# Layer stack with linear recurrences, windowed attention and gated feed-forward blocks

A Trainium2 kernel in raw Bass, and a series of changes to it. Each change is traced through the code, then its result is given.

The program first queues all work in Python on five queues, V, A, G, T and D, and then emits each queue to its own engine. A queued entry carries the tokens (semaphore, count) that its engine waits for, and an entry queued by `put` with `inc` true raises its own queue's semaphore by one. Weight chunks are loaded into three `RAW` slots by D and, unless they are in `as_is`, copied to `WH` on A and completed by a subtraction into `WL` on V, so that T can form their products from high and low halves in eight PSUM banks handed out by `bank` and `give`. Residual updates in `add_x` and scalings in `scale_x` that write `X` also queue a `Square` on A into one of four `SQ` slots, which T sums with a ones matrix for the next `rms`. The flag `st["hold"]` makes `split_to` put its V subtraction aside in `held` until `release` queues it.

## The inputs

The reference program's inputs, by name, type and shape:

~~~text
x: float32 [1, 256, 1024]
mix_norm: float32 [2, 1024]
w_in: float32 [2, 1024, 6672]
dn_conv: float32 [2, 5, 1536]
dn_a_log: float32 [2, 2, 4]
dn_dt_bias: float32 [2, 2, 4]
dn_norm: float32 [2, 128]
hg_lb_logits: float32 [2, 2, 512]
hg_norm: float32 [2, 128]
w_branch_dn: float32 [2, 512, 1024]
w_branch_hg: float32 [2, 512, 1024]
w_out: float32 [2, 1024, 1024]
ffn_norm: float32 [2, 1024]
w_up: float32 [2, 1024, 5632]
ffn_conv: float32 [2, 3, 2816]
ffn_conv_bias: float32 [2, 2816]
w_down: float32 [2, 2816, 1024]
final_norm: float32 [1024]
norm_attn_2: float32 [2, 1024]
norm_ffn_2: float32 [2, 1024]
a_w_in_2: float32 [1, 1024, 2608]
a_cmp_pos_2: float32 [1, 2, 32, 64]
a_cmp_w1_2: float32 [1, 2, 2048, 256]
a_cmp_w2_2: float32 [1, 2, 256, 64]
a_w_out_2: float32 [1, 1024, 1024]
kv_norm_2: float32 [1024]
b_w_kv_2: float32 [1024, 256]
b_w_q_2: float32 [1, 1024, 1024]
b_sinks_2: float32 [1, 16]
b_w_out_2: float32 [1, 1024, 1024]
ffn_w_in_2: float32 [2, 1024, 5632]
ffn_conv_w_2: float32 [2, 3, 5632]
ffn_conv_b_2: float32 [2, 5632]
ffn_w_out_2: float32 [2, 2816, 1024]
final_norm_2: float32 [1024]
~~~

## The kernel

This version passes the check below. Parts that the changes do not touch are left out, as marked.

~~~python
import numpy as np
from contextlib import ExitStack
import concourse.bass as bass
from concourse import mybir
F = mybir.dt.float32
R = mybir.dt.float32r
U8 = mybir.dt.uint8
ALU = mybir.AluOpType
ACT = mybir.ActivationFunctionType
AX = mybir.AxisListType.X
NEG = -1e30
EPS = 1e-6
NRAW = 3
NWS = 3
DFF_T = 22
def par_layout():
    at, n = {}, 0
    for name, w in [("mix_norm", 16), ("ffn_norm", 16), ("final_norm", 8), ("norm_attn_2", 16),
                    ("norm_ffn_2", 16), ("kv_norm_2", 8), ("final_norm_2", 8), ("dn_conv", 120),
                    ("dn_norm", 2), ("hg_norm", 2), ("lb", 16), ("ffn_conv", 132), ("ffn_conv_bias", 44),
                    ("ffn_conv_w_2", 264), ("ffn_conv_b_2", 88), ("a_log", 16), ("dt_bias", 16),
                    ("sinks", 16), ("pe_k", 16), ("pe_v", 16)]:
        at[name] = n
        n += w
    return at, n
CN = {n: i * 128 for i, n in enumerate(
    ["ident", "TU", "TL", "MF", "MZ", "MB", "MP", "ROT"])}
CN_COS, CN_SIN = 8 * 128, 8 * 128 + 256
CN_CC, CN_CS = 8 * 128 + 512, 8 * 128 + 527
CN_CM, CN_CV = 8 * 128 + 542, 8 * 128 + 542 + 32
CN_W = CN_CV + 32
class Sem:
    def __init__(self, handle):
        self.h, self.n = handle, 0
class Queue:
    def __init__(self, sem):
        self.s, self.items = Sem(sem), []
    def put(self, fn, *deps, inc=True):
        if inc:
            self.s.n += 1
        self.items.append((deps, fn, (self.s.h, 1) if inc else None))
        return (self.s, self.s.n)
    def dma(self, fn, sem, *deps):
        sem.n += 16
        self.items.append((deps, fn, (sem.h, 16)))
        return (sem, sem.n)
    def now(self):
        return (self.s, self.s.n)
    def emit(self, eng):
# ... lines 50 to 67 left out
def program(nc, a, stop=None, tap=None):
    P_AT, P_W = par_layout()
    ctx = ExitStack()
    with ctx:
        def sb(name, w, dt=F):
            return ctx.enter_context(nc.sbuf_tensor(name, [128, w], dt))
        def new_sem(name):
            return ctx.enter_context(nc.semaphore(name))
        WH, WL = sb("WH", NWS * 2048, R), sb("WL", NWS * 2048, R)
        RAW = sb("RAW", NRAW * 2048)
        XH, XL = sb("XH", 2048, R), sb("XL", 2048, R)
        X = sb("X", 2048)
        C = sb("C", CN_W)
        PR = sb("PR", P_W)
        MK = sb("MK", 21 * 128, U8)
        M16 = sb("M16", 3 * 128, mybir.dt.bfloat16)
        id16, mb16, mp16 = (M16[:, 128 * j:128 * j + 128] for j in range(3))
        SM = sb("SM", 512)
        ONES = sb("ONES", 128)
        SB = sb("SB", 13312)
        with nc.sbuf_tensor("SA", [128, 11280], F) as SA:
            pass
        INH, INL = sb("INH", 22 * 256, R), sb("INL", 22 * 256, R)
        PS = [ctx.enter_context(nc.psum_tensor(f"PS{i}", [128, 512], F)) for i in range(8)]
        V, A, G, T, D = (Queue(new_sem(n)) for n in ("s_v", "s_a", "s_g", "s_t", "s_d"))
# ... lines 93 to 99 left out
        def par(name, i=0, n=1):
            return PR[:, P_AT[name] + i:P_AT[name] + i + n]
        def cn(name, w=128):
            return C[:, CN[name]:CN[name] + w]
        ident, ones = cn("ident"), ONES[:, :]
        def v3(x, n):
            return x.rearrange("p (a b) -> p a b", a=n)
        def fence():
            return [V.now(), A.now(), G.now(), T.now()]
        def tt(out, x, y, op, *deps, q=V):
            return q.put(lambda e: e.tensor_tensor(out, x, y, op), *deps)
        def ts(out, x, s1, s2, op0, op1=None, *deps, q=V):
            if op1 is None:
                return q.put(lambda e: e.tensor_scalar(out, x, s1, None, op0), *deps)
            return q.put(lambda e: e.tensor_scalar(out, x, s1, s2, op0, op1), *deps)
        def stt(out, x, s, y, op0, op1, *deps):
            return V.put(lambda e: e.scalar_tensor_tensor(out=out, in0=x, scalar=s, in1=y, op0=op0, op1=op1), *deps)
        def cp(out, x, *deps, q=V):
            if q is A:
                return A.put(lambda e: e.copy(out, x), *deps)
            return q.put(lambda e: e.tensor_copy(out, x), *deps)
        def act(out, x, f, *deps, bias=0.0, scale=1.0, acc=None):
            if acc is not None:
                return A.put(lambda e: e.activation(out, x, f, bias=bias, scale=scale, accum_out=acc), *deps)
            return A.put(lambda e: e.activation(out, x, f, bias=bias, scale=scale), *deps)
        def tables(name):
            A.put(lambda e: e.preload_act_table_set(name), inc=False)
        def mm(out, l, r, start, stop, *deps, inc=False):
            return T.put(lambda e: e.matmul(out, l, r, start=start, stop=stop, skip_group_check=True), *deps, inc=inc)
        def tr(out, x, *deps, inc=False, k=128):
            return T.put(lambda e: e.transpose(out, x, ident[0:k, 0:k]), *deps, inc=inc)
        free = [(i, None) for i in range(8)]
        def bank():
            i, deps = free.pop(0)
            return i, PS[i], deps
        def give(i, *deps):
            free.append((i, list(deps)))
        plan = []
        def mix_plan(l):
# ... lines 139 to 147 left out
        def ffn_plan(up, down):
            for c in range(11):
                plan.append((up[c], 2048))
                plan.append((up[11 + c], 2048))
            for c in range(11):
                plan.append((down[c], 2048))
# ... lines 154 to 157 left out
        for c in [4, 5, 6, 7, "w0", 8, "w1", 9, "w2", 10, "w3", 0, 1, 2, 3]:
            if c in ("w0", "w1", "w2", "w3"):
                as_is.add(len(plan))
                plan.append((a["cmp_w1"][int(c[1])], 2048))
            else:
# ... lines 163 to 171 left out
        ffn_plan(a["f2_in1"], a["f2_out1"])
        st = {"load": 0, "split": 0, "use": 0, "pair": 0, "hold": False}
        held = []
        loaded, halves, read_at, pe_read, pair_of, chunk_of = {}, {}, {}, {}, {}, {}
        def load_to(c):
            while st["load"] <= min(c, len(plan) - 1):
                i = st["load"]
                if i >= NRAW and i - NRAW not in read_at:
                    return
                src, w = plan[i]
                s = i % NRAW
                loaded[i] = D.dma(lambda e, o=RAW[:, s * 2048:s * 2048 + w], r=src: e.dma_start(o, r),
                                  s_raw[s], read_at.get(i - NRAW))
                st["load"] += 1
        def split_to(c):
            while st["split"] <= min(c, len(plan) - 1):
                i = st["split"]
                st["split"] += 1
                load_to(i)
                if i in as_is:
                    load_to(i + NRAW)
                    continue
                w = plan[i][1]
                n = pair_of[i] = st["pair"]
                chunk_of[n] = i
                st["pair"] += 1
                raw = RAW[:, (i % NRAW) * 2048:(i % NRAW) * 2048 + w]
                h = WH[:, (n % NWS) * 2048:(n % NWS) * 2048 + w]
                lo = WL[:, (n % NWS) * 2048:(n % NWS) * 2048 + w]
                war = pe_read[chunk_of[n - NWS]] if n >= NWS else None
                t1 = A.put(lambda e, o=h, r=raw: e.copy(o, r), loaded[i], war)
                def low(i=i, lo=lo, raw=raw, h=h, t1=t1, war=war):
                    t2 = V.put(lambda e: e.tensor_tensor(lo, raw, h.bitcast(F), ALU.subtract), t1, loaded[i], war)
                    halves[i] = [t1, t2]
                    read_at[i] = [t1, t2]
                    load_to(i + NRAW)
                if st["hold"]:
                    held.append(low)
                else:
                    low()
        def release():
            for low in held:
                low()
            held.clear()
            st["hold"] = False
        def chunk(ahead=NWS - 1):
            i = st["use"]
            st["use"] += 1
            split_to(i + ahead)
            s = (pair_of[i] % NWS) * 2048
            return i, WH[:, s:s + plan[i][1]], WL[:, s:s + plan[i][1]], halves[i]
        def chunk_as_is():
            i = st["use"]
            st["use"] += 1
            split_to(i + NWS - 1)
            s = (i % NRAW) * 2048
            return i, RAW[:, s:s + plan[i][1]], loaded[i]
        def done(i, tok):
            if i in as_is:
                read_at[i] = [tok]
                load_to(st["split"] - 1 + NRAW)
            else:
                pe_read[i] = [tok]
        def split_act(src, hi, lo, *deps):
            t1 = A.put(lambda e: e.copy(hi, src), *deps)
            return [t1, V.put(lambda e: e.tensor_tensor(lo, src, hi.bitcast(F), ALU.subtract), t1, *deps)]
        def tri(out, pairs, deps, inc_last, kdeps=None):
            n = len(pairs)
            tok = None
            for k, (lh, ll, rh, rl) in enumerate(pairs):
# ... lines 242 to 247 left out
        def feat(nk, xh, xl, xdeps, width=256, xo=0):
            i, wh, wl, wd = chunk()
            out = []
            n = width // 128
            for g in range(0, n, 2):
                b, ps, bd = bank()
                for k in range(nk):
                    x = slice((xo + k) * 256, (xo + k) * 256 + 256)
                    for j in range(2):
                        s = slice(k * width + (g + j) * 128, k * width + (g + j) * 128 + 128)
                        o = ps[:, j * 256:j * 256 + 256]
                        mm(o, wh[:, s], xh[:, x], k == 0 and j == 0, False, wd, bd, xdeps[xo + k])
                        mm(o, wh[:, s], xl[:, x], False, False)
                        tok = mm(o, wl[:, s], xh[:, x], False, k == nk - 1, inc=k == nk - 1 and j == 1)
                out.append((b, ps, tok))
            done(i, tok)
            return out
# ... lines 265 to 276 left out
        def narrow(nk, xh, xl, xdeps, width, buf, *war):
# ... lines 278 to 287 left out
            return t
        def turned(width, buf, dep):
            b, ps, bd = bank()
            for j in range(2):
                tok = tr(ps[:, j * width:j * width + width], buf[:, j * 128:j * 128 + 128], dep, bd, inc=j == 1, k=width)
            return b, v3(ps[:, 0:2 * width], 2), tok
        MKF = SB[:, 4096:6784]
# ... lines 295 to 300 left out
        t_mkf = D.dma(lambda e: e.dma_start(MKF, a["mk"]), s_mk)
        eps = SM[:, 0:1]
        LB = SM[:, 8:24]
        OML = SM[:, 24:40]
        t_eps = V.put(lambda e: e.memset(eps, EPS))
        t_one = V.put(lambda e: e.memset(ones, 1.0))
        for q in (V, A):
            q.items.append(([t_par], lambda e: None, None))
        tables("natural_log_exp_and_others")
        def masks():
            for q in (V, A, T):
                q.items.append(([t_cn], lambda e: None, None))
            t = V.put(lambda e: e.tensor_copy(MK[:, :], MKF), t_mkf)
            for j, n in enumerate(("ident", "MB", "MP")):
                t = V.put(lambda e, j=j, n=n: e.tensor_copy(M16[:, 128 * j:128 * j + 128], cn(n)))
            return t
        rs = SM[:, 256:512]
        SQ = [SB[:, 512 * n:512 * n + 512] for n in range(4)]
        nrm = {}
        def sq_start():
            nrm["bank"] = bank()
            nrm["free"] = fence()
            nrm["n"] = 0
            nrm["pend"] = []
        def sq_add(xs, dep):
            n = nrm["n"]
            t = act(SQ[n], X[:, xs], ACT.Square, dep, nrm["free"])
            nrm["pend"].append((n, t))
            nrm["n"] += 1
        def sq_flush():
            b, ps, bd = nrm["bank"]
            for n, t in nrm["pend"]:
                sq = SQ[n]
                mm(ps[:, 0:256], ones, sq[:, 0:256], n == 0, False, t, bd)
                nrm["tok"] = mm(ps[:, 0:256], ones, sq[:, 256:512], False, n == 3, inc=n == 3)
            nrm["pend"] = []
        def rms():
            sq_flush()
            b, ps, bd = nrm["bank"]
            t = act(rs, ps[:, 0:256], ACT.Ln, nrm["tok"], t_eps, V.now(), bias=eps, scale=1.0 / 1024)
            give(b, t)
            return act(rs, rs, ACT.Exp, t, scale=-0.5)
        def normed(wname, wi, t_rs, xdeps, war, war_hn=None):
            hn = SB[:, 2048:4096]
            sl = [slice(k * 256, k * 256 + 256) for k in range(8)]
            th, tl = [], []
            def low(k):
                tl.append(V.put(lambda e: e.tensor_tensor(XL[:, sl[k]], hn[:, sl[k]], XH[:, sl[k]].bitcast(F),
                                                          ALU.subtract), th[k], war))
            for k in range(8):
                t1 = stt(hn[:, sl[k]], X[:, sl[k]], par(wname, wi * 8 + k), rs, ALU.mult, ALU.mult, t_rs, xdeps, war_hn or war)
                th.append(A.put(lambda e, k=k: e.copy(XH[:, sl[k]], hn[:, sl[k]]), t1, war))
                if k:
                    low(k - 1)
                if k == 3 and st["use"] == 0:
                    split_to(1)
            low(7)
            return [[x, y] for x, y in zip(th, tl)]
        def norm(wname, wi, xdeps):
            war = [T.now(), V.now(), A.now()]
            t = rms()
            return normed(wname, wi, t, xdeps, war)
        def add_x(outs, f0, half=False):
            toks = []
            for n, (b, ps, tok) in enumerate(outs):
                s = slice((f0 + 2 * n) * 256, (f0 + 2 * n) * 256 + 512)
                if half:
                    t = stt(X[:, s], ps[:, :], 0.5, X[:, s], ALU.mult, ALU.add, tok)
                else:
                    t = tt(X[:, s], X[:, s], ps[:, :], ALU.add, tok)
                give(b, t)
                toks.append(t)
                sq_add(s, t)
            return toks
        def project(xdeps, half=False):
            tx = []
            sq_start()
            for c in range(4):
                st["hold"] = True
                r = feat(8, XH, XL, xdeps)
                sq_flush()
                tx += add_x(r, 2 * c, half)
                release()
            return tx
        q_, k_, vt = SA[:, 0:1024], SA[:, 1024:2048], SA[:, 2048:3072]
        it, hq = SA[:, 3072:4096], SA[:, 4096:5120]
        bb = SA[:, 5120:5120 + 8 * 258].rearrange("p (c t) -> p c t", c=8)
        kk_ = SA[:, 7184:9232]
        vf = SA[:, 9232:10256]
        ZR = [SA[:, 9232:10256], SA[:, 10256:11280], SA[:, 0:1024]]
        ATd, ATc, QKT = SB[:, 0:2048], SB[:, 2048:3072], SB[:, 3072:6144]
        XI, XT = SB[:, 6144:8192], SB[:, 8192:10240]
        YBs = [SB[:, 10240:10752], SB[:, 10752:11264], SA[:, 1024:1536], SA[:, 1536:2048]]
        att = SB[:, 11264:13312]
        def lower_bounds():
            lb = PR[:, P_AT["lb"]:P_AT["lb"] + 16]
            w = SM[:, 136:200]
            m, e, s = w[:, 0:8], w[:, 8:24], w[:, 24:32]
# ... lines 399 to 401 left out
            t = act(e, e, ACT.Exp, tj)
            t = tt(s, e[:, 0:8], e[:, 8:16], ALU.add, t)
            t = V.put(lambda e_: e_.reciprocal(s, s), t)
            for j in range(2):
                tj = tt(e[:, 8 * j:8 * j + 8], e[:, 8 * j:8 * j + 8], s, ALU.mult, t)
            t = tt(w[:, 32:40], e[:, 0:8], e[:, 8:16], ALU.add, tj)
            tt(LB[:, 0:8], e[:, 0:8], e[:, 0:8], ALU.subtract, t)
            t = tt(LB[:, 8:16], w[:, 32:40], e[:, 0:8], ALU.subtract, t)
            t = ts(LB, LB, 0.0, 1.0, ALU.max, ALU.min, t)
            return ts(OML, LB, -1.0, 1.0, ALU.mult, ALU.add, t)
        lbs = []
        def mixer(l, xdeps):
# ... lines 414 to 419 left out
            def finish():
                c, cv, dst, tl = late.pop(0)
                t_qkv.append(act(dst, cv, ACT.Silu, tl, f0))
                if c < 4:
                    sx = slice(c * 512, c * 512 + 512)
                    ssq.append(act(XT[:, sx], qk[:, sx], ACT.Square, t_qkv[c], f0))
            def norms(ns):
                for n in ns:
                    b, ps, bd = bank()
                    nb.append((b, ps, mm(ps[:, :], ones, XT[:, n * 512:n * 512 + 512], True, True, ssq[n], bd, inc=True)))
            for c in range(6):
                (b, ps, tok), = feat(8, XH, XL, xh)
# ... lines 432 to 438 left out
                for sh in (0, 1, 3, 4):
                    o = sh - 2
                    lo, hi = max(0, -o), min(256, 256 - o)
                    for h in range(2):
                        w = par("dn_conv", l * 60 + sh * 12 + 2 * c + h)
                        out = cv[:, h * 256 + lo:h * 256 + hi]
                        tl[h] = stt(out, ps[:, h * 256 + lo + o:h * 256 + hi + o], w, out, ALU.mult, ALU.add, tl[h])
                give(b, tl[0], tl[1])
                if c:
# ... lines 448 to 475 left out
            nea = sg[:, 96:104]
            t1 = act(w1, pv[:, :, 0:8], ACT.Exp, tok, f0, scale=-1.0)
            t1 = ts(w1, w1, 1.0, None, ALU.add, None, t1)
            t1 = V.put(lambda e: e.reciprocal(beta, w1), t1)
            t_beta = ts(nbeta, beta, -1.0, None, ALU.mult, None, t1)
            dtb = par("dt_bias", l * 8, 8).unsqueeze(1).to_broadcast([128, 2, 8])
            t2 = tt(w2, pv[:, :, 8:16], dtb, ALU.add, tok, f0)
            give(b, t1, t2)
            t1 = ts(w1, w2, -1.0, None, ALU.mult, None, t2, t_beta)
            t1 = tt(w1, w1, w2, ALU.min, t1)
            t1 = act(w1, w1, ACT.Exp, t1)
            t1 = act(w1, w1, ACT.Ln, t1, bias=1.0)
            t1 = stt(w2, w2, 0.0, w1, ALU.max, ALU.add, t1)
            t3 = act(nea, par("a_log", l * 8, 8), ACT.Exp, f0)
            t3 = ts(nea, nea, -1.0, None, ALU.mult, None, t3)
# ... lines 491 to 494 left out
            mm(gcp[:, 0, 0:4], cn("TU"), g[:, 0, 0:4], True, True, t_g, bd)
            mm(gcp[:, 1, 0:4], ones, g[:, 0, 0:4], True, False)
            mm(gcp[:, 1, 0:4], cn("TU"), g[:, 1, 0:4], False, True)
            mm(gcp[:, 1, 4:8], cn("TL"), g[:, 1, 4:8], True, True)
            mm(gcp[:, 0, 4:8], ones, g[:, 1, 4:8], True, False)
            tok = mm(gcp[:, 0, 4:8], cn("TL"), g[:, 0, 4:8], False, True, inc=True)
            t_gc = cp(gc, gcp, tok)
# ... lines 502 to 507 left out
            for n in (0, 2, 1, 3):
                b, ps, tok = nb[n]
                sx = slice(n * 512, n * 512 + 512)
                t = act(rq[:, sx], ps[:, :], ACT.Ln, tok, t_eps, f0, bias=eps)
                give(b, t)
                tr1[n] = act(rq[:, sx], rq[:, sx], ACT.Exp, t, scale=-0.5)
            t_k = []
            zb = V.put(lambda e: e.memset(bb[:, :, 0:1], 0.0), f0)
            HT = [[SB[:, 6144 + 512 * (3 * n + m):6656 + 512 * (3 * n + m)] for m in range(3)] for n in range(1)]
            HT.append([SB[:, 7680:8192], SB[:, 10240:10752], SB[:, 10752:11264]])
            def forget(c, r):
# ... lines 519 to 523 left out
                def logs():
                    te = act(E_, E_, ACT.Exp, t)
                    t1 = act(L1, E_, ACT.Ln, te, war, bias=1.0)
                    for j in range(2):
                        i = 2 * c + j
                        s1 = slice(j * 256, j * 256 + 256)
                        t2 = act(L2[:, s1], E_[:, s1], ACT.Ln, te, war, t_lb, bias=1.0, scale=LB[:, l * 8 + i:l * 8 + i + 1])
                    return t1, t2
                def rest(t1, t2):
                    t3 = tt(L2, L2, L1, ALU.subtract, t2, t1)
                    tr_ = act(L1, L1, ACT.Exp, t3, scale=-1.0)
                    for j in range(2):
                        i = 2 * c + j
                        s1 = slice(j * 256, j * 256 + 256)
                        V.put(lambda e, i=i, s1=s1: e.tensor_tensor_scan(
                            bb[:, i, 1:257], onesrow, L2[:, s1], 0.0, ALU.mult, ALU.add), t3, f0, zb)
                    for j in range(2):
                        i = 2 * c + j
                        s1 = slice(j * 256, j * 256 + 256)
                        t_k.append(stt(kk_[:, i * 256:i * 256 + 256], E_[:, s1], OML[:, l * 8 + i:l * 8 + i + 1],
                                       L1[:, s1], ALU.mult, ALU.mult, tr_, f0))
                return logs, rest
            logs, rest = forget(0, r0)
            lg = logs()
            tq, tk = [], []
            def unit(n):
                sx, sk = slice(n * 512, n * 512 + 512), slice(1024 + n * 512, 1536 + n * 512)
                tq.append(stt(q_[:, sx], q_[:, sx], 128.0 ** -0.5, rq[:, sx], ALU.mult, ALU.mult, tr1[n]))
                tk.append(tt(k_[:, sx], k_[:, sx], rq[:, sk], ALU.mult, tr1[n + 2]))
            unit(0)
            unit(1)
            rest(*lg)
            t_vt = []
            for j in range(2):
                b, ps, bd = bank()
                for h in range(4):
                    tok = tr(ps[:, h * 128:h * 128 + 128], vf[:, h * 256 + j * 128:h * 256 + j * 128 + 128], t_qkv[4:], bd, inc=h == 3)
                t = cp(vt[:, j * 512:j * 512 + 512], ps[:, :], tok, f0, q=A)
                give(b, t)
                t_vt.append(t)
            t_vf = tok
            Dm = [att[:, 384 * n:384 * n + 384] for n in range(4)]
            dfree = [[tq, tk]] * 4
            ATdv = ATd.rearrange("p (d j h n) -> p d j h n", d=2, j=2, h=4)
            ATcv = ATc.rearrange("p (d h n) -> p d h n", d=2, h=4)
            QKv = QKT.rearrange("p (d h n) -> p d h n", d=2, h=4)
            f1 = [V.now(), A.now()]
            def dn_setup(h, between):
                bg, pg, bgd = bank()
                bq, pq, bqd = bank()
                for s in range(2):
                    ks = k_[:, h * 256 + s * 128:h * 256 + s * 128 + 128]
                    mm(pg[:, s * 256:s * 256 + 256], ks, k_[:, h * 256:h * 256 + 256], True, True, tk[h // 2], bgd)
                    tgq = mm(pq[:, s * 256:s * 256 + 256], ks, q_[:, h * 256:h * 256 + 256], True, True, tq[h // 2], bqd, inc=s == 1)
                rows = []
                for d in range(2):
                    c = 4 * d + h
                    b, ps, bd = bank()
                    x, o, tri_, lo, hi = (0, 1, "TU", slice(0, 128), slice(128, 256)) if d == 0 else \
                        (1, 0, "TL", slice(128, 256), slice(0, 128))
                    mm(ps[:, lo], gB[:, x, c], cn(tri_), True, True, t_gB, bd)
                    mm(ps[:, hi], gB[:, x, c], ones, True, False)
                    rows.append((b, ps, mm(ps[:, hi], gB[:, o, c], cn(tri_), False, True, inc=True)))
                tes = []
                for d in range(2):
                    c = 4 * d + h
                    b, ps, tok = rows[d]
                    dm, df = Dm[c % 2 + 2 * d], dfree[c % 2 + 2 * d]
                    main, minor = (0, 1) if d == 0 else (1, 0)
                    m0 = C[:, CN["MF"]:CN["MF"] + 256] if d == 0 else C[:, CN["MZ"]:CN["MZ"] + 256]
                    m1 = cn("MF") if d == 0 else cn("MB")
                    ms = slice(128, 256) if d == 0 else slice(0, 128)
                    t1 = stt(dm[:, 0:256], ps[:, 0:256], gc[:, main, c:c + 1], m0, ALU.subtract, ALU.min, tok, t_gc, *df)
                    t2 = stt(dm[:, 256:384], ps[:, ms], gc[:, minor, c:c + 1], m1, ALU.subtract, ALU.min, t_gc)
                    give(b, t1, t2)
                    tes.append(act(dm, dm, ACT.Exp, t2, t1))
                lg = between()
                for d in range(2):
                    c = 4 * d + h
                    dm, te = Dm[c % 2 + 2 * d], tes[d]
                    main, minor = (0, 1) if d == 0 else (1, 0)
                    dg, cr = (slice(0, 128), slice(128, 256)) if d == 0 else (slice(128, 256), slice(0, 128))
                    go = main * 256
                    gm = minor * 256 + (128 if d == 0 else 0)
                    nb, bt = nbeta[:, main, c:c + 1], beta[:, main, c:c + 1]
                    nb1, bt1 = nbeta[:, minor, c:c + 1], beta[:, minor, c:c + 1]
                    stt(ATdv[:, d, main, h], pg[:, go + dg.start:go + dg.stop], nb, dm[:, dg], ALU.mult, ALU.mult, te, tgq, t_beta, f1)
                    stt(ATcv[:, d, h], pg[:, go + cr.start:go + cr.stop], nb, dm[:, cr], ALU.mult, ALU.mult)
                    stt(ATdv[:, d, minor, h], pg[:, gm:gm + 128], nb1, dm[:, 256:384], ALU.mult, ALU.mult)
                    stt(QKv[:, d, h, 0:256], pq[:, go:go + 256], bt, dm[:, 0:256], ALU.mult, ALU.mult)
                    t4 = stt(QKv[:, d, h, 256:384], pq[:, gm:gm + 128], bt1, dm[:, 256:384], ALU.mult, ALU.mult)
                    dfree[c % 2 + 2 * d] = [t4]
                give(bg, V.now())
                give(bq, V.now())
                return lg
            t_it = []
            def it_chunk(c):
                b, ps, tok = tokm(8, XH, XL, xh)
                t = cp(v3(it, 2)[:, :, c * 256:c * 256 + 256], v3(ps[:, :], 2), tok, f0, q=A)
                give(b, t)
                t_it.append(t)
            rn = r1
            for h in range(4):
                logs, rest = forget(h + 1, rn) if h < 3 else (None, None)
                def between():
                    st["hold"] = True
                    r = feat(8, XH, XL, xh) if h < 2 else it_chunk(h - 2)
                    st["hold"] = False
                    return r, logs() if logs else None
                rn, lg = dn_setup(h, between)
                release()
                if rest:
                    rest(*lg)
            t_bb = V.now()
            t_at = V.now()
            MKv = MK[:, :].rearrange("p (k l n) -> p k l n", k=3, l=7)
            XIv, XTv = (x.rearrange("p (g h n) -> p g h n", g=4, h=4) for x in (XI, XT))
            ATg = ATd.rearrange("p (g h n) -> p g h n", g=4, h=4)
            YBv = [y.rearrange("p (h n) -> p h n", h=4) for y in YBs]
            attv = att.rearrange("p (h s t) -> p h s t", h=4, s=2)
            f2 = fence()
            idb = ident.unsqueeze(1).to_broadcast([128, 16, 128])
            ti = cp(v3(XI, 16), idb, f2)
            ti2 = cp(v3(XT, 16), idb, f2, q=A)
            t_x = [[ti, ti2] for _ in range(4)]
            def mask(kind, lv):
                return MKv[:, kind, lv].unsqueeze(1).to_broadcast([128, 4, 128])
            def cpred(out, m, data, *deps):
                return V.put(lambda e: e.copy_predicated(out, m, data), *deps)
            def place(out, ps, kind, lv, tok, *deps):
                if lv < 5 or (kind == 2 and lv == 5):
                    return cpred(out, mask(kind, lv), ps, tok, *deps)
                B = 2 << lv
# ... lines 657 to 672 left out
            def dn_y(g4, lv):
                b, ps, bd = bank()
                for h in range(4):
                    tok = mm(ps[:, h * 128:h * 128 + 128], ATg[:, g4, h], XIv[:, g4, h], True, True, t_x[g4], bd, inc=h == 3)
                ty = cp(YBv[g4], v3(ps[:, :], 4), tok, ylast[g4], f2, q=A)
                give(b, ty)
                return ty
# ... lines 680 to 698 left out
            def cut(x, B):
                return x.rearrange("p (h n b) -> p h n b", h=4, b=B)
            def hg_exp(n):
                if n >= len(items):
                    return
                kind, lv = items[n]
                z = ZR[n % 3]
                B = 2 << lv
# ... lines 707 to 716 left out
            def hg_mul(n):
                if n >= len(items):
                    return
                kind, lv = items[n]
# ... lines 721 to 724 left out
                B = 2 << lv
# ... lines 726 to 748 left out
            def hg_step(n):
                hg_mm(n)
                hg_exp(n + 2)
                hg_mul(n + 1)
# ... lines 753 to 793 left out
            W = ATd.rearrange("p (d j h n) -> p d j h n", d=2, j=2, h=4)
            TM = [YBv[0], YBv[1]]
# ... lines 796 to 800 left out
            def zproj(c):
                (b, ps, tok), = feat(8, XH, XL, xh)
                t = cp(zg[:, c * 512:c * 512 + 512], ps[:, :], tok, f3, q=A)
                give(b, t)
                t_z.append(t)
            def o_hg(p):
# ... lines 807 to 814 left out
                t_o.append(t)
            def w_solve(d, j, rhs, dep):
                b, ps, bd = bank()
                for h in range(4):
                    tok = mm(ps[:, h * 128:h * 128 + 128], XTv[:, 2 * d + j, h], rhs[:, h], True, True, dep, t_x[2 * d + j], bd, inc=h == 3)
                tw[d, j] = cp(W[:, d, j], v3(ps[:, :], 4), tok, f3, q=A)
                give(b, tw[d, j])
# ... lines 822 to 852 left out
            sqo = att
            t_sq = [act(sqo[:, s], O[:, s], ACT.Square, t_o, T.now()) for s in (slice(1024, 2048), slice(0, 1024))]
            zproj(2)
            t_r = [None] * 4
            for c in (2, 3, 0, 1):
                s = slice(c * 512, c * 512 + 512)
                b, ps, bd = bank()
                tok = mm(ps[:, :], ones, sqo[:, s], True, True, t_sq[0 if c > 1 else 1], bd, inc=True)
                t = act(rr[:, s], ps[:, :], ACT.Ln, tok, t_eps, f3, tw[1, 0], tw[0, 1], bias=eps, scale=1.0 / 128)
                give(b, t)
                t_r[c] = act(rr[:, s], rr[:, s], ACT.Exp, t, scale=-0.5)
            zproj(3)
            tables("silu_and_others")
# ... lines 866 to 869 left out
            for c in range(8):
                (b, ps, tok), = feat(8, XH, XL, xh)
                if c < 4:
# ... lines 873 to 877 left out
                    t_y += split_act(O[:, s], INH[:, s], INL[:, s], t, t_or, f3)
                t = act(gt[c // 4][:, (c % 4) * 512:(c % 4) * 512 + 512], ps[:, :], ACT.Tanh, tok, t_or, scale=0.5)
                give(b, t)
                t_gt.append(t)
            xfree = [T.now()]
            tmp = [SB[:, 4096:4608], SB[:, 4608:5120]]
            tmpf = [t_or, t_or]
            t_mg = []
            for c in range(2):
                r1 = feat(4, INH, INL, [t_y] * 8, width=512)
                tas = []
                for n in range(2):
                    s = slice((4 * c + 2 * n) * 256, (4 * c + 2 * n) * 256 + 512)
                    b1, p1, k1 = r1[n]
                    tas.append(stt(gt[0][:, s], gt[0][:, s], 1.0, p1[:, :], ALU.add, ALU.mult, t_gt, k1))
                    give(b1, tas[n])
                r2 = feat(4, INH, INL, [t_y] * 8, width=512, xo=4)
                hs = []
                for n in range(2):
                    s = slice((4 * c + 2 * n) * 256, (4 * c + 2 * n) * 256 + 512)
                    b2, p2, k2 = r2[n]
                    tb = stt(gt[1][:, s], gt[1][:, s], 1.0, p2[:, :], ALU.add, ALU.mult, t_gt, k2)
                    give(b2, tb)
                    td = tt(tmp[n], gt[0][:, s], gt[1][:, s], ALU.add, tas[n], tb, tmpf[n])
                    hs.append((td, A.put(lambda e, s=s, n=n: e.copy(XH[:, s], tmp[n]), td, xfree)))
                for n in range(2):
                    s = slice((4 * c + 2 * n) * 256, (4 * c + 2 * n) * 256 + 512)
                    r = [hs[n][1], tt(XL[:, s], tmp[n], XH[:, s].bitcast(F), ALU.subtract, *hs[n], xfree)]
                    tmpf[n] = r
                    t_mg += [r, r]
            tx = project(t_mg, half=True)
            tables("natural_log_exp_and_others")
            return tx
        onesrow = ONES[:, 0:1].to_broadcast([128, 256])
        def down(t_in):
            banks = [bank() for _ in range(4)]
            sq_start()
            for c in range(11):
                st["hold"] = c == 10
                i, wh, wl, wd = chunk()
                order = [(kk, f) for kk in range(2) for f in range(8)] if c < 10 else \
                    [(kk, f) for f in range(8) for kk in range(2)]
                for kk, f in order:
                    k = 2 * c + kk
                    xs = slice(k * 256, k * 256 + 256)
                    ws = slice(kk * 1024 + f * 128, kk * 1024 + f * 128 + 128)
                    _, ps, bd = banks[f // 2][:3]
                    o = ps[:, (f % 2) * 256:(f % 2) * 256 + 256]
                    first = k == 0 and f % 2 == 0
                    mm(o, wh[:, ws], INH[:, xs], first, False, wd, bd if k == 0 else None, t_in[k])
                    mm(o, wh[:, ws], INL[:, xs], False, False)
                    last = k == 21
                    tok = mm(o, wl[:, ws], INH[:, xs], False, last, inc=(f == 7 and kk == 1) or (last and f % 2 == 1))
                    if last and f % 2 == 1:
                        banks[f // 2] = banks[f // 2] + (tok,)
                done(i, tok)
            tx = add_x([(b, ps, tok) for b, ps, _, tok in banks], 0)
            release()
            return tx
        def conv_bank(out, ps, offs, ws, biases, deps, war):
            for h in range(2):
                t = act(out[:, h * 256:h * 256 + 256], ps[:, h * 256:h * 256 + 256], ACT.Identity, deps, war,
                        bias=biases[h], scale=ws[h][0])
            toks = [t, t]
            for n in (1, 2):
                o = offs[n]
                lo, hi = max(0, -o), min(256, 256 - o)
                for h in range(2):
                    b = h * 256
                    toks[h] = stt(out[:, b + lo:b + hi], ps[:, b + lo + o:b + hi + o], ws[h][n],
                                  out[:, b + lo:b + hi], ALU.mult, ALU.add, toks[h])
            return toks
        def ffn1(l, xdeps):
            xh = norm("ffn_norm", l, xdeps)
# ... lines 952 to 956 left out
            for c in range(11):
                (bg, pg, kg), = feat(8, XH, XL, xh)
                (bu, pu, ku), = feat(8, XH, XL, xh)
                if c == 10:
                    split_to(st["use"] + 2)
                w = bufs[c % 3]
                fs = (2 * c, 2 * c + 1)
# ... lines 964 to 976 left out
        def ffn2(l, xdeps):
# ... lines 978 to 984 left out
            def gate():
                c, w, t, tu = late.pop(0)
                t = tt(w[:, 1024:1536], w[:, 1024:1536], w[:, 512:1024], ALU.mult, t, tu)
                s = slice(c * 512, c * 512 + 512)
                r = split_act(w[:, 1024:1536], INH[:, s], INL[:, s], t, f0)
                bfree[c % 3] = [r]
                t_in[2 * c] = t_in[2 * c + 1] = r
            for c in range(11):
                (ba, pa, ka), = feat(8, XH, XL, xh)
                (bu, pu, ku), = feat(8, XH, XL, xh)
                if c == 10:
                    split_to(st["use"] + 2)
                w = bufs[c % 3]
                tl = []
# ... lines 999 to 1006 left out
                late.append((c, w, t, tl[2:]))
                if c:
                    gate()
            gate()
            tables("natural_log_exp_and_others")
            return down(t_in)
        def scale_x(wname, xdeps, dst=X):
            t = rms()
            toks = []
            if dst is X:
                sq_start()
            for k in range(8):
                s = slice(k * 256, k * 256 + 256)
                toks.append(stt(dst[:, s], X[:, s], par(wname, k), rs, ALU.mult, ALU.mult, t, xdeps))
                if dst is X and k % 2:
                    sq_add(slice(k * 256 - 256, k * 256 + 256), toks[-2:])
            return toks
        COS, SIN = C[:, CN_COS:CN_COS + 256], C[:, CN_SIN:CN_SIN + 256]
        def rope_tile(out, src, plain, rot, cs, sn, tmp, deps, war, n=256):
            b, ps, bd = bank()
            if plain is not None:
                mm(ps[:, 0:n], plain, src, True, True, bd, *deps)
            tok = mm(ps[:, 256:256 + n], rot, src, True, True, bd, *deps, inc=True)
            t1 = tt(tmp, ps[:, 256:256 + n], sn, ALU.mult, tok, *war)
            t2 = tt(out, ps[:, 0:n] if plain is not None else src, cs, ALU.mult, tok, *war)
            give(b, t1, t2)
            return tt(out, out, tmp, ALU.add, t1, t2)
        Q = SA[:, 0:2048]
        KS = SA[:, 2048:3072]
        KW = SA[:, 3072:4096]
        VS = SA[:, 4096:5120]
        VW = SA[:, 5120:6144]
        KCX, VCX = SA[:, 6144:7168 + 128], SA[:, 7296:8448]
        RAWQ = SB[:, 4096:6144]
        TMP = SB[:, 6144:7168]
        def rope_q(c, t, f0, tq):
            for i in (2 * c, 2 * c + 1):
                tq.append(rope_tile(Q[:, i * 256:i * 256 + 256], RAWQ[:, i * 256:i * 256 + 256], None, cn("ROT"),
                                    COS, SIN, TMP[:, (i % 2) * 256:(i % 2) * 256 + 256], [t], [f0, tq[i - 2] if i > 1 else None]))
        def nsa(xdeps):
# ... lines 1047 to 1050 left out
            CD = SA[:, 8960:9472]
# ... lines 1052 to 1062 left out
            CX = [SA[:, 6144:6144 + 960], SA[:, 7168:7168 + 960]]
            t_cx = [[], []]
            def cmp_in(n, raw, tk):
                pe = par("pe_k" if n == 0 else "pe_v", 0, 16).unsqueeze(2).to_broadcast([128, 16, 15])
                cx = CX[n].rearrange("p (q c) -> p q c", q=16)
                for g in range(4):
                    b, ps, bd = bank()
                    tok = mm(ps[:, 0:256], (d0, d1)[g % 2], raw[:, (g // 2) * 256:(g // 2) * 256 + 256], True, True, tk, t_cd, bd, inc=True)
                    pv = ps[:, 0:256].rearrange("p (i q) -> p q i", q=16)
                    t1 = tt(cx[0:64, :, g * 15:g * 15 + 15], pv[0:64, :, 0:15], pe[0:64], ALU.add, tok, f0)
                    t2 = tt(cx[64:128, :, g * 15:g * 15 + 15], pv[64:128, :, 1:16], pe[64:128], ALU.add, tok, f0)
                    give(b, t1, t2)
                    t_cx[n] += [t1, t2]
            hid = SB[:, 10240:10240 + 240]
            kcr, KCc, tmpc = SB[:, 10720:10780], SB[:, 10784:10844], SB[:, 10848:10908]
            HT_ = [SB[0:60, 11424 + 256 * n:11680 + 256 * n] for n in range(2)]
            KC = SB[:, 11936:12064]
            KCv = KC.rearrange("p (g r n) -> p g r n", g=4, r=2)
            t_kc0 = V.put(lambda e: e.memset(KC, 0.0), f0)
            VC = SB[:, 10912:11424]
# ... lines 1083 to 1096 left out
            def hidden_turn(n):
                b, ps, bd = bank()
                for hd in range(2):
                    tok = tr(ps[:, hd * 60:hd * 60 + 60], HT_[n][:, hd * 128:hd * 128 + 128], t_ht[n], bd, inc=hd == 1, k=60)
                t_hid.append(cp(hid[:, n * 120:n * 120 + 120], ps[:, 0:120], tok, f0))
                give(b, t_hid[n])
# ... lines 1103 to 1140 left out
            def q_chunk(c):
                (b, ps, tok), = feat(8, XH, XL, xh)
                t = cp(RAWQ[:, c * 512:c * 512 + 512], ps[:, :], tok, f0, q=A)
                give(b, t)
                traw.append(t)
# ... lines 1146 to 1177 left out
            PC = SA[:, 8448:8448 + 512]
# ... lines 1179 to 1219 left out
        def att_loop(items, Q, kvs, grp, PBs, PTs, sts, fs, tq, tks, tvs, gl, t_gl, pcv, VC, t_VC, t_pc, extra):
# ... lines 1221 to 1237 left out
            def soft(i):
# ... lines 1239 to 1242 left out
                P = PBs[i % 4]
# ... lines 1244 to 1261 left out
            def turn(i):
                h, j = items[i]
                P = PBs[i % 4]
                PT = PTs[i % 3]
# ... lines 1266 to 1279 left out
            def av(i):
# ... lines 1281 to 1283 left out
                PT = PTs[i % 3]
# ... lines 1285 to 1319 left out
        def swa(xdeps):
# ... lines 1321 to 1325 left out
            CD = SA[:, 8960:9472]
# ... lines 1327 to 1377 left out
            for i in range(16 + 5):
# ... lines 1379 to 1389 left out
                if 0 <= k < 16:
                    P, PT = PBs[k % 5], PTs[k % 3]
# ... lines 1392 to 1468 left out
        def emit(q, eng):
            q.emit(eng)
        @block.sync
        def _(e):
            emit(D, e)
        @block.tensor
        def _(e):
            emit(T, e)
        @block.scalar
        def _(e):
            emit(A, e)
        @block.vector
        def _(e):
            emit(V, e)
        @block.gpsimd
        def _(e):
            emit(G, e)
# ... lines 1486 to 1490 left out
    def put(name, m):
        cn[:, CN[name]:CN[name] + 128] = m
# ... lines 1493 to 1505 left out
    def rope(pos):
        ang = (pos.astype(f)[None, :] * inv[p % 32][:, None]).astype(f)
        return np.cos(ang).astype(f), (np.sin(ang) * sign[:, None]).astype(f)
# ... lines 1509 to 1524 left out
def chunks(w, nk, width):
    K, N = w.shape
    x = w.reshape(K // (128 * nk), nk, 128, N // width, width).transpose(0, 3, 2, 1, 4)
    return np.ascontiguousarray(x).reshape(-1, 128, nk * width)
# ... lines 1529 to 1568 left out
def kernel(**inputs):
# ... lines 1570 to 1573 left out
    aps = {n: nc.dram_tensor(n, x.shape, mybir.dt.from_np(x.dtype), kind="ExternalInput").ap()
           for n, x in arrays.items()}
    aps["out"] = nc.dram_tensor("out", (128, 2048), F, kind="ExternalOutput").ap()
# ... lines 1577 to 1581 left out
~~~

## The check

Each version is built for the chip and then run in the instruction-level simulator with its race detector on. The run must end, and the outputs must be finite and agree with the reference within bounds. A version can fail by a data race (a PSUM bank conflict among them), a semaphore race, a deadlock, NaN or inf, wrong values, a read of memory that it has not written, or a refusal by the build. The simulator fills memory that was never written with NaN and refuses most reads of bytes that still belong to an earlier tile.

## Change 1, to the kernel above

~~~diff
--- before.py
+++ after.py
@@ -1019,7 +1019,7 @@
                 s = slice(k * 256, k * 256 + 256)
                 toks.append(stt(dst[:, s], X[:, s], par(wname, k), rs, ALU.mult, ALU.mult, t, xdeps))
                 if dst is X and k % 2:
-                    sq_add(slice(k * 256 - 256, k * 256 + 256), toks[-2:])
+                    sq_add(slice(k * 256 - 256, k * 256 + 256), toks)
             return toks
         COS, SIN = C[:, CN_COS:CN_COS + 256], C[:, CN_SIN:CN_SIN + 256]
         def rope_tile(out, src, plain, rot, cs, sn, tmp, deps, war, n=256):
~~~

In `scale_x`, each `sq_add` call now receives the list `toks` itself as its dependency, where it received a slice with the last two tokens. Two things are to be checked: whether every token that a `Square` on A finds in `toks` at emission can be reached without V waiting on that `Square`, and whether each `Square` still waits for both scalings of the part of `X` it reads.

`put` stores `deps` in `self.items` by reference, and the `@block` functions emit after everything has been queued. `scale_x` appends eight tokens to `toks`, so each of its four `Square` entries waits for all eight scalings. Inside that loop `sq_add` puts only on A, and the matmuls stay in `nrm["pend"]` until `sq_flush`, so the eight scalings stand together on V. Each waits on `xdeps` and on `t`, the `Exp` of `rms`, which stands on A ahead of the first `Square`. V can therefore run all eight while A stands at that `Square`, and the wait is met.

For odd `k` the `Square` reads columns `k * 256 - 256` to `k * 256 + 256` of `X`, which are blocks `k - 1` and `k`. Their tokens are entries `k - 1` and `k` of `toks`, both among the eight. `nrm["free"]` still guards the slot, and T still waits on the `Square` token kept in `nrm["pend"]`. The six added waits of each `Square` can delay A but remove no wait, and each read still follows its two writes.

Verdict: it passes the check.

Result: the version passed the check.

## Change 2, to the kernel above

This one passes the check and is taken as given; a later change starts from it.

~~~diff
--- before.py
+++ after.py
@@ -376,11 +376,8 @@
             tx = []
             sq_start()
             for c in range(4):
-                st["hold"] = True
                 r = feat(8, XH, XL, xdeps)
-                sq_flush()
                 tx += add_x(r, 2 * c, half)
-                release()
             return tx
         q_, k_, vt = SA[:, 0:1024], SA[:, 1024:2048], SA[:, 2048:3072]
         it, hq = SA[:, 3072:4096], SA[:, 4096:5120]
~~~

## Change 3, to the kernel above

~~~diff
--- before.py
+++ after.py
@@ -913,7 +913,6 @@
             banks = [bank() for _ in range(4)]
             sq_start()
             for c in range(11):
-                st["hold"] = c == 10
                 i, wh, wl, wd = chunk()
                 order = [(kk, f) for kk in range(2) for f in range(8)] if c < 10 else \
                     [(kk, f) for f in range(8) for kk in range(2)]
~~~

`down` no longer sets `st["hold"]`, so the low-half subtractions split off during its last chunk enter V's queue before the additions of `add_x`. Two things are to be checked: whether `st["hold"]` is False at every entry to `down`, so that `halves[i]` exists when `chunk` reads it, and whether those subtractions wait on nothing that depends on the later `add_x`.

`st` starts with `"hold": False`. `project` sets it True and closes every trip with `release()`, which writes False. `between` sets it True and then False around one chunk, and `down` still ends in `release()`. With the flag False at entry, `split_to` runs each `low` at once, and `low` writes `halves[i]` and `read_at[i]`. `chunk` calls `split_to(i + ahead)` before it reads `halves[i]`, so the entry exists.

At `c == 10` the new split, where the plan still has one, is chunk `i + 2`. Its subtraction waits on `t1`, on `loaded`, and on `pe_read` of the pair `NWS` = 3 earlier, at newest chunk `i - 1`, recorded by `done` in the trip `c == 9`. Those matmuls and the ones ahead of them in `down` wait on `t_in`, on halves and on bank tokens, all queued before this point. On A the copy `t1` stands ahead of the four `Square` entries that `add_x` queues. The last chunk's matmuls need `halves[i]`, split earlier, and not this subtraction. V therefore runs the subtraction first and the four additions of `add_x` after it, and no wait points back.

Verdict: it passes the check.

Result: the version passed the check.

## Change 4, to the kernel above

This one passes the check and is taken as given; a later change starts from it.

~~~diff
--- before.py
+++ after.py
@@ -631,7 +631,9 @@
                     st["hold"] = False
                     return r, logs() if logs else None
                 rn, lg = dn_setup(h, between)
-                release()
+                for low in held:
+                    low()
+                held.clear()
                 if rest:
                     rest(*lg)
             t_bb = V.now()
~~~

## Change 5, on top of change 4

~~~diff
--- before.py
+++ after.py
@@ -209,11 +209,6 @@
                     held.append(low)
                 else:
                     low()
-        def release():
-            for low in held:
-                low()
-            held.clear()
-            st["hold"] = False
         def chunk(ahead=NWS - 1):
             i = st["use"]
             st["use"] += 1
@@ -318,26 +313,25 @@
         SQ = [SB[:, 512 * n:512 * n + 512] for n in range(4)]
         nrm = {}
         def sq_start():
-            nrm["bank"] = bank()
             nrm["free"] = fence()
-            nrm["n"] = 0
-            nrm["pend"] = []
+            nrm["sq"] = []
+            nrm["sum"] = None
         def sq_add(xs, dep):
-            n = nrm["n"]
-            t = act(SQ[n], X[:, xs], ACT.Square, dep, nrm["free"])
-            nrm["pend"].append((n, t))
-            nrm["n"] += 1
-        def sq_flush():
-            b, ps, bd = nrm["bank"]
-            for n, t in nrm["pend"]:
-                sq = SQ[n]
-                mm(ps[:, 0:256], ones, sq[:, 0:256], n == 0, False, t, bd)
-                nrm["tok"] = mm(ps[:, 0:256], ones, sq[:, 256:512], False, n == 3, inc=n == 3)
-            nrm["pend"] = []
+            n = len(nrm["sq"])
+            nrm["sq"].append(act(SQ[n], X[:, xs], ACT.Square, dep, nrm["free"]))
+            if n:
+                sq_sum(n - 1)
+        def sq_sum(n):
+            t = nrm["sum"]
+            for h in ((1,) if n == 0 else (0, 1)):
+                t = tt(SQ[0][:, 0:256], SQ[0][:, 0:256], SQ[n][:, h * 256:h * 256 + 256], ALU.add, nrm["sq"][n], t)
+            nrm["sum"] = t
         def rms():
-            sq_flush()
-            b, ps, bd = nrm["bank"]
-            t = act(rs, ps[:, 0:256], ACT.Ln, nrm["tok"], t_eps, V.now(), bias=eps, scale=1.0 / 1024)
+            b, ps, bd = bank()
+            mm(ps[:, 0:256], ones, SQ[3][:, 0:256], True, False, nrm["sq"][3], bd)
+            mm(ps[:, 0:256], ones, SQ[3][:, 256:512], False, False)
+            tok = mm(ps[:, 0:256], ones, SQ[0][:, 0:256], False, True, nrm["sum"], inc=True)
+            t = act(rs, ps[:, 0:256], ACT.Ln, tok, t_eps, V.now(), bias=eps, scale=1.0 / 1024)
             give(b, t)
             return act(rs, rs, ACT.Exp, t, scale=-0.5)
         def normed(wname, wi, t_rs, xdeps, war, war_hn=None):
@@ -376,11 +370,8 @@
             tx = []
             sq_start()
             for c in range(4):
-                st["hold"] = True
                 r = feat(8, XH, XL, xdeps)
-                sq_flush()
                 tx += add_x(r, 2 * c, half)
-                release()
             return tx
         q_, k_, vt = SA[:, 0:1024], SA[:, 1024:2048], SA[:, 2048:3072]
         it, hq = SA[:, 3072:4096], SA[:, 4096:5120]
@@ -915,7 +906,6 @@
             banks = [bank() for _ in range(4)]
             sq_start()
             for c in range(11):
-                st["hold"] = c == 10
                 i, wh, wl, wd = chunk()
                 order = [(kk, f) for kk in range(2) for f in range(8)] if c < 10 else \
                     [(kk, f) for f in range(8) for kk in range(2)]
@@ -933,9 +923,7 @@
                     if last and f % 2 == 1:
                         banks[f // 2] = banks[f // 2] + (tok,)
                 done(i, tok)
-            tx = add_x([(b, ps, tok) for b, ps, _, tok in banks], 0)
-            release()
-            return tx
+            return add_x([(b, ps, tok) for b, ps, _, tok in banks], 0)
         def conv_bank(out, ps, offs, ws, biases, deps, war):
             for h in range(2):
                 t = act(out[:, h * 256:h * 256 + 256], ps[:, h * 256:h * 256 + 256], ACT.Identity, deps, war,
@@ -1021,7 +1009,7 @@
                 s = slice(k * 256, k * 256 + 256)
                 toks.append(stt(dst[:, s], X[:, s], par(wname, k), rs, ALU.mult, ALU.mult, t, xdeps))
                 if dst is X and k % 2:
-                    sq_add(slice(k * 256 - 256, k * 256 + 256), toks[-2:])
+                    sq_add(slice(k * 256 - 256, k * 256 + 256), toks)
             return toks
         COS, SIN = C[:, CN_COS:CN_COS + 256], C[:, CN_SIN:CN_SIN + 256]
         def rope_tile(out, src, plain, rot, cs, sn, tmp, deps, war, n=256):
~~~

The change removes `release` and the holds in `project` and `down`, sums most squares on V through `sq_sum`, takes the bank in `rms`, and passes `toks` whole to `sq_add`. Two things are to be checked: whether `SQ[0][:, 0:256]` holds the first three slots' full sum when T reads it, and whether each `Square` waits only on V work queued ahead of the `sq_sum` additions that wait on it.

`sq_sum(0)` queues one addition, the right half of `SQ[0]` onto its left half, while `sq_sum(1)` and `sq_sum(2)` queue two each. One half plus five added halves make six, which is all of the first three slots. Each addition waits on its `Square` and, after the first, on the addition before it, and T's third matmul waits on `nrm["sum"]`, the fifth. The sum is complete wherever V gets that far.

In `add_x` a `Square` receives one token, queued ahead of every `sq_sum` that waits on it. `scale_x` passes the list `toks`; `put` keeps the reference, and emission finds eight tokens in it. V's order there is scalings 0 to 3, the addition of `sq_sum(0)`, then scalings 4 and 5.

Counted from the loop's start, V adds 4 to `s_v` and stops at its fifth entry, the addition, which waits on the `Square` of slot 0. That `Square` waits for scaling 4, the sixth entry. V's queue is strict FIFO, so scaling 4 cannot pass the addition. A waits for V and V for A.

Verdict: it deadlocks.

Result: the version deadlocked.

~~~text
DeadlockException: Deadlock detected!
simulate(): machine quiescent with 20 timeline(s) still parked — deadlock:
  Core 0: ACT waits for DVE, DVE waits for ACT.
  Core 0: ACT is stuck at I-15588 (EventSemaphore, just before kernel.py:124): s_v (Sem100) is 971 and must be >= 973. DVE I-18577 (TensorTensor, kernel.py:110) would add 1, but DVE is stuck at it; 938 more instructions would add to it.
  Core 0: DVE is stuck at I-18577 (TensorTensor, kernel.py:110): s_a (Sem101) is 649 and must be >= 650. ACT I-15590 (Activation, kernel.py:124) would add 1, but comes 2 instructions after I-15588, where ACT is stuck; 511 more instructions would add to it.
[cut]
~~~

## Change 6, on top of change 2

~~~diff
--- before.py
+++ after.py
@@ -318,26 +318,25 @@
         SQ = [SB[:, 512 * n:512 * n + 512] for n in range(4)]
         nrm = {}
         def sq_start():
-            nrm["bank"] = bank()
             nrm["free"] = fence()
-            nrm["n"] = 0
-            nrm["pend"] = []
+            nrm["sq"] = []
+            nrm["sum"] = None
         def sq_add(xs, dep):
-            n = nrm["n"]
-            t = act(SQ[n], X[:, xs], ACT.Square, dep, nrm["free"])
-            nrm["pend"].append((n, t))
-            nrm["n"] += 1
-        def sq_flush():
-            b, ps, bd = nrm["bank"]
-            for n, t in nrm["pend"]:
-                sq = SQ[n]
-                mm(ps[:, 0:256], ones, sq[:, 0:256], n == 0, False, t, bd)
-                nrm["tok"] = mm(ps[:, 0:256], ones, sq[:, 256:512], False, n == 3, inc=n == 3)
-            nrm["pend"] = []
+            n = len(nrm["sq"])
+            nrm["sq"].append(act(SQ[n], X[:, xs], ACT.Square, dep, nrm["free"]))
+            if n:
+                sq_sum(n - 1)
+        def sq_sum(n):
+            t = nrm["sum"]
+            for h in ((1,) if n == 0 else (0, 1)):
+                t = tt(SQ[0][:, 0:256], SQ[0][:, 0:256], SQ[n][:, h * 256:h * 256 + 256], ALU.add, nrm["sq"][n], t)
+            nrm["sum"] = t
         def rms():
-            sq_flush()
-            b, ps, bd = nrm["bank"]
-            t = act(rs, ps[:, 0:256], ACT.Ln, nrm["tok"], t_eps, V.now(), bias=eps, scale=1.0 / 1024)
+            b, ps, bd = bank()
+            mm(ps[:, 0:256], ones, SQ[3][:, 0:256], True, False, nrm["sq"][3], bd)
+            mm(ps[:, 0:256], ones, SQ[3][:, 256:512], False, False)
+            tok = mm(ps[:, 0:256], ones, SQ[0][:, 0:256], False, True, nrm["sum"], inc=True)
+            t = act(rs, ps[:, 0:256], ACT.Ln, tok, t_eps, V.now(), bias=eps, scale=1.0 / 1024)
             give(b, t)
             return act(rs, rs, ACT.Exp, t, scale=-0.5)
         def normed(wname, wi, t_rs, xdeps, war, war_hn=None):
@@ -1016,7 +1015,7 @@
                 s = slice(k * 256, k * 256 + 256)
                 toks.append(stt(dst[:, s], X[:, s], par(wname, k), rs, ALU.mult, ALU.mult, t, xdeps))
                 if dst is X and k % 2:
-                    sq_add(slice(k * 256 - 256, k * 256 + 256), toks[-2:])
+                    sq_add(slice(k * 256 - 256, k * 256 + 256), toks)
             return toks
         COS, SIN = C[:, CN_COS:CN_COS + 256], C[:, CN_SIN:CN_SIN + 256]
         def rope_tile(out, src, plain, rot, cs, sn, tmp, deps, war, n=256):
~~~

The change sums the squares of the first three `SQ` slots on V through `sq_sum`, takes the bank and issues the matmuls in `rms`, and passes `toks` whole to `sq_add`. Two things are to be checked: whether all tokens a `Square` in `scale_x` waits on come from V entries ahead of the `sq_sum` that waits on it, and whether the three matmuls in `rms` cover every square once.

`scale_x` calls `sq_add` at `k` = 1, 3, 5 and 7, each time with the same list `toks`. `put` keeps that list in `self.items`, so the `Square` of slot 0, queued when two tokens were in it, is emitted with eight. At `k` = 3 the second `sq_add` calls `sq_sum(0)`, whose single `tt` enters V behind scalings 0 to 3 and ahead of scalings 4 to 7. It waits on `nrm["sq"][0]`, the `Square` of slot 0.

V finishes four scalings and stands at that `tt`, which would give the fifth increment. The `Square` needs the sixth, from scaling 4. The Trainium skill's PSUM page calls the VectorE queue strict FIFO, so scaling 4 stays behind the `tt`. A holds at the `Square`, V holds at the `tt`, and each lacks the other's increment.

In `rms` two matmuls take the halves of `SQ[3]` and the third takes `SQ[0][:, 0:256]`, meant to hold the other six halves. Those eight halves are each covered once, but here the additions that build the sum never start.

Verdict: it deadlocks.

Result: the version deadlocked.

~~~text
DeadlockException: Deadlock detected!
simulate(): machine quiescent with 20 timeline(s) still parked — deadlock:
  Core 0: ACT waits for DVE, DVE waits for ACT.
  Core 0: ACT is stuck at I-15588 (EventSemaphore, just before kernel.py:124): s_v (Sem100) is 971 and must be >= 973. DVE I-18573 (TensorTensor, kernel.py:110) would add 1, but DVE is stuck at it; 938 more instructions would add to it.
  Core 0: DVE is stuck at I-18573 (TensorTensor, kernel.py:110): s_a (Sem101) is 649 and must be >= 650. ACT I-15590 (Activation, kernel.py:124) would add 1, but comes 2 instructions after I-15588, where ACT is stuck; 511 more instructions would add to it.
[cut]
~~~
